# A change to a kernel

A Trainium2 kernel in raw Bass. Each change is traced through the code before it is run; then its result is given, and at the end why.

## The inputs

From the reference program:

~~~python
D_MODEL = 1024
BATCH = 1
SEQ = 256
DEPTH = 2
HEAD_DIM = 64
N_HEADS_DIFF = 4
N_HEADS_FOX = 4
N_HEADS_SB = 4
N_HEADS_DSA = 4
N_IDX_HEADS = 8
IDX_DIM = 64
TOPK_MAX = 256
ROPE_THETA = 500000.0
ROPE_DIM = HEAD_DIM // 4
Q_BLOCK = 128
D_FF = 2816
N_BRANCH = 4
NORM_EPS = 1e-6
SUBLN_EPS = 1e-5
W_DIFF = N_HEADS_DIFF * 2 * HEAD_DIM
W_FOX = N_HEADS_FOX * HEAD_DIM
W_SB = N_HEADS_SB * HEAD_DIM
W_DSA = N_HEADS_DSA * HEAD_DIM
IN_SPLITS = (
    W_DIFF, W_DIFF, W_DIFF,
    W_FOX, W_FOX, W_FOX, N_HEADS_FOX,
    W_SB, W_SB, W_SB,
    W_DSA, W_DSA, W_DSA, N_IDX_HEADS * IDX_DIM, IDX_DIM, N_IDX_HEADS,
)
IN_WIDTH = sum(IN_SPLITS)
DEPTH_2 = 1
CTX_LEN = 256
GRID_W = 64
H_A = 4
DK_A = 128
DV_A = 128
C_A = H_A * DV_A
SHORT_CONV = 5
CHUNK = 64
H_B = 8
N_B = 64
C_B = H_B * N_B
LORA_W = 64
LORA_A = 64
LORA_G = 128
A_COLS = 4 * C_A + 4 * H_A
B_COLS = 3 * C_B + 2 * LORA_W + 2 * LORA_A + LORA_G
IN_COLS = A_COLS + B_COLS + 2 * D_MODEL
N_GROUPS = 4
TOP_K = 2
def setup_inputs(seed=0):
    out = dict(first_inputs(seed))
    for name, value in second_inputs(seed + 1).items():
        if name != "x":
            out[name + "_2"] = value
    return out
def setup_inputs(seed=0):
    import zlib
    import numpy as np
    out = dict(_drawn_inputs(seed))
    spreads = {}
    factors = {'ffn1_norm': 3.379,
     'mix_norm': 2.924,
     'lam_q2': 7.79,
     'lam_k2': 3.192,
     'diff_gain': 5.582,
     'b_gate': 8.0,
     'ffn2_norm': 4.225,
     'ada_b_2': 5.162,
     'norm_mix_g_2': 3.646,
     'gdn_a_log_2': 3.123,
     'gdn_onorm_g_2': 7.61,
     'rwkv_w2_2': 6.528,
     'rwkv_a0_2': 8.0,
     'rwkv_k_k_2': 35.024,
     'rwkv_k_a_2': 4.048,
     'rwkv_lnx_g_2': 64.0,
     'rwkv_lnx_b_2': 64.0,
     'router_grp_b_2': 200.0,
     'router_exp_b_2': 56.832,
     'c_ctx_2': 4.399,
     'norm_ffn_g_2': 8.0,
     'router_grp_2': 4.484,
     'router_exp_2': 4.494,
     'moe_w_gate_2': 4.345,
     'moe_w_up_2': 4.003,
     'moe_w_down_2': 4.021}
    for name, (base, spread) in spreads.items():
        noise = np.random.default_rng([zlib.crc32(name.encode()), seed]).standard_normal(out[name].shape)
        drawn = base * np.exp(spread * noise) if base else spread * noise
        out[name] = __import__('jax').numpy.asarray(drawn.astype(out[name].dtype))
    for name, factor in factors.items():
        out[name] = (out[name] * factor).astype(out[name].dtype)
    return out
~~~

## The kernel

This version passes the check below. Parts that the changes do not touch are left out, as marked.

~~~python
import math
from contextlib import ExitStack
import numpy as np
import concourse.bass as bass
from concourse import mybir
F32 = mybir.dt.float32
F32R = mybir.dt.float32r
I32 = mybir.dt.int32
ALU = mybir.AluOpType
ACT = mybir.ActivationFunctionType
AXX = mybir.AxisListType.X
T = 256
DM = 1024
KD = 8
FF = 2816
NFF = 22
# ... lines 17 to 32 left out
    one = np.ones((128, 128))
# ... lines 34 to 58 left out
SHARED = {name: sem for sem, names in dict(
# ... lines 60 to 68 left out
    unit_k="unit_kk kk_in", gdn_v="neg_a beta_g cumg_out qk_dec q_dec g64 d_in", pad_zero="shift_zero shift_ones low_rank_zero g2 sil_zero", gdn_mask="masked_e masked_l",
    gdn_rows="kb k_dec", inv_0="inv_own", rw_v="bt kt pr bon e1l both yb_v").items() for name in names.split()}
# ... lines 71 to 79 left out
    def did(self, name, *key, by=1):
        count = SHARED.get(name, name)
        self.n[count] = self.n.get(count, 0) + by
        self.value[(name, *key)] = self.n[count]
        return self.sem(name), by
    def at(self, name, *key):
        return self.sem(name), self.known[(name, *key)] if self.known else 1
    def upto(self, name):
        return self.sem(name), self.n[SHARED.get(name, name)]
# ... lines 89 to 91 left out
    def wait_ge(self, sem, value):
        if self.seen.get(id(sem), 0) < value:
            self.engine.wait_ge(sem, value)
            self.seen[id(sem)] = value
# ... lines 96 to 120 left out
O_CST, O_RB, O_XT, O_H, O_VEC, O_SM = 0, 3912, 16200, 18248, 22344, 22728
STAGE = 24024
X_HIGH, X_LOW, W_HIGH, W_LOW = (STAGE + x for x in (12800, 14848, 16896, 23040))
def attention_order():
    order, count = [], {"gate": 0, "third": 0, "run": 0}
# ... lines 126 to 172 left out
def program(nc, A, out, known):
    stack = ExitStack()
    with stack:
        counts = Counts(nc, stack, known)
        did, at, upto = counts.did, counts.at, counts.upto
        PE, DV, AC, PO, SP = (Queue(x) for x in (nc.tensor, nc.vector, nc.scalar, nc.gpsimd, nc.sync))
        V, S, P, M = nc.vector, nc.scalar, nc.gpsimd, nc.tensor
        def sb(name, col, shape, dt=F32):
            return nc.alloc_sbuf_tensor_at(name, [128, *shape], dt, offset=BASE + 4 * col)[:]
        CST = sb("CST", O_CST, [NC])
        RB = sb("RB", O_RB, [NSLOT, 4096])
        XT = sb("XT", O_XT, [KD, T])
        H = sb("H", O_H, [2, KD * T])
        VEC = sb("VEC", O_VEC, [3, 128])
        SM = sb("SM", O_SM, [1300])
# ... lines 188 to 190 left out
        EPS = SM[:, 400:402]
        PS = [stack.enter_context(nc.psum_tensor(f"ps{i}", [128, 512], F32))[:] for i in range(8)]
        bank_at, bank_free, bank_of = {}, [()] * 8, {}
        every_bank = tuple(range(8))
        def bank(product, *readers, among=every_bank):
            n = bank_at.get(among, 0)
            b = among[n % len(among)]
            bank_at[among] = n + 1
            for mark in bank_free[b]:
                PE.wait_ge(*at(*mark))
            bank_free[b] = readers
            bank_of[product] = b
            return PS[b]
        def ps_of(*product):
            return PS[bank_of[product]]
        def view(tensor, col, *dims):
            n = int(np.prod(dims))
            v = tensor[:, col:col + n]
            if len(dims) == 1:
                return v
            names = "abcd"[:len(dims)]
            return v.rearrange(f"p ({' '.join(names)}) -> p {' '.join(names)}",
                               **{c: d for c, d in zip(names[1:], dims[1:])})
        def cst(col, n=128):
            return CST[:, col:col + n]
        ident, ones = cst(C_ID), cst(C_ONE)
        def vec(r):
            return VEC[:, r // 128, r % 128:r % 128 + 1]
        def vec8(r):
            return VEC[:, r // 128, r % 128:r % 128 + 8]
        def mm(o, lhsT, rhs, start, stop):
            return M.matmul(o, lhsT, rhs, start=start, stop=stop, skip_group_check=True)
        def mm3(o, w, x, start, stop):
            (wh, wl), (xh, xl) = w, x
# ... lines 225 to 230 stand in the diff
            for x in (PE, DV, AC, PO):
                for mark in marks:
                    x.wait_ge(*at(*mark))
        jobs, job_no, ring_jobs = [], {}, [0]
        def job(key, fill, free, slot=None):
            job_no[key] = len(jobs)
            if slot is None:
                slot = ring_jobs[0] % NSLOT
                ring_jobs[0] += 1
            jobs.append((fill, free, slot))
        def fill_gu(w, c):
            def f(slot):
                v = slot.rearrange("p (k g n) -> p k g n", k=KD, g=2)
                return [(v[:, :, 0, :], rows(w)[:, :, c:c + 256]),
                        (v[:, :, 1, :], rows(w)[:, :, FF + c:FF + c + 256])]
            return f
        def fill_k(w, k0, nk, c0, nc_):
            def f(slot):
                v = slot[:, 0:nk * nc_].rearrange("p (k n) -> p k n", k=nk)
                return [(v, rows(w)[:, k0:k0 + nk, c0:c0 + nc_])]
            return f
        def fill_by_row(w, nk, c0, nc_):
            def f(slot):
                v = slot[:, 0:nk * nc_].rearrange("p (k n) -> p k n", k=nk)
                return [(v[:, k], rows(w)[:, k, c0:c0 + nc_]) for k in range(nk)]
            return f
        def fill_two(l):
            def f(slot):
                v = slot.rearrange("p (b n) -> p b n", b=2)
                return [(v[:, i, :].rearrange("p (k n) -> p k n", k=2), rows(A[n][l]))
                        for i, n in enumerate(("w_br_b", "w_br_c"))]
            return f
        def fill_e(e):
# ... lines 264 to 279 left out
        def jobs_ffn(f, wgu, wd):
# ... lines 281 to 285 left out
            for g in range(2):
                for i, (k0, nk) in enumerate(((0, 8), (8, 8), (16, 6))):
                    job(("down", f, 3 * g + i), fill_k(wd, k0, nk, 512 * g, 512),
# ... lines 289 to 323 left out
        slots = [RB[:, i, :] for i in range(NSLOT)] + [sb(f"EX{i}", STAGE + c, [4096]) for i, c in enumerate(
            (13568, 17664, 21760, 9472, 4736))] + [sb("EX5", O_H, [4096])]
# ... lines 326 to 349 left out
        class Stream:
            def __init__(self, wh, wl):
                self.wh, self.wl, self.n, self.halves = wh, wl, wh.shape[1], []
                self.high_at = self.low_at = 0
            def pair(self, h):
                _, (_, k, n, _, _) = self.halves[h]
                return tuple(w[:, h % self.n, 0:k * n].rearrange("p (k n) -> p k n", k=k)
                             for w in (self.wh, self.wl))
# ... lines 358 to 366 left out
            def low(self, upto_half):
                while self.low_at < min(upto_half, len(self.halves)):
                    h = self.low_at
                    mark, (key, _, _, of, _) = self.halves[h]
                    hi, lo = self.pair(h)
                    DV.wait_ge(*at("high", *mark))
                    V.tensor_tensor(lo, of(slot_of(*key)), hi.bitcast(F32), ALU.subtract).then_inc(*did("low", *mark))
# ... lines 374 to 388 left out
        def stream(name):
            return Stream(sb("wh" + name, W_HIGH, [3, 2048], F32R), sb("wl" + name, W_LOW, [3, 2048], F32R))
        XN = sb("XN", STAGE, [2, DM])
        LATER = H[:, 1, 1024:2048]
        VR = [sb("VR", STAGE + 2048, [128]), LATER[:, 0:128], LATER[:, 128:256]]
# ... lines 394 to 457 left out
        def enter_act():
            for c in (0, 4):
                AC.wait_ge(*at("turned", "x", c))
                S.activation(XT[:, c:c + 2, :].rearrange("p c n -> p (c n)"), ps_of("turned", "x", c),
                             ACT.Copy).then_inc(*did("x_in_a", c))
        def enter_dve():
            for c in (2, 6):
                DV.wait_ge(*at("turned", "x", c))
                V.tensor_copy(XT[:, c:c + 2, :].rearrange("p c n -> p (c n)"),
# ... lines 467 to 516 left out
            c2 = float(np.float32(TWO_PI - c1))
            c3 = float(np.float32(TWO_PI - c1 - c2))
            for j, shift in ((part, 0.25 * part),):
                DV.wait_ge(*upto("v"))
                if j:
                    DV.wait_ge(*at("sine", j - 1))
                V.tensor_scalar(RR, ANG, 1.0 / TWO_PI, shift, ALU.mult, ALU.add).then_inc(*did("v"))
                DV.wait_ge(*upto("v"))
                V.tensor_copy(KI, RR).then_inc(*did("v"))
                DV.wait_ge(*upto("v"))
                V.tensor_copy(KF, KI).then_inc(*did("v"))
                DV.wait_ge(*upto("v"))
                src = ANG
                for cc in (c1, c2, c3):
                    V.scalar_tensor_tensor(out=RR, in0=KF, scalar=-cc, in1=src, op0=ALU.mult,
                                           op1=ALU.add).then_inc(*did("v"))
                    DV.wait_ge(*upto("v"))
                    src = RR
                V.tensor_scalar(RR, RR, 2.0 * math.pi * shift, 3.14159, ALU.add, ALU.min).then_inc(*did("v"))
                DV.wait_ge(*upto("v"))
                V.tensor_scalar(RR, RR, -3.14159, None, ALU.max).then_inc(*did("angle", j))
        def sum_pe(st, sq, squared, n=KD):
            ps = bank(("sum", st), ("root", st))
            for k in range(n):
                PE.wait_ge(*at(*squared(k)))
                ins = mm(ps[:, 0:T], ones, sq[:, k, :], k == 0, k == n - 1)
            ins.then_inc(*did("sum", st))
        def root_act(st, n, scale, eps, dst):
            AC.wait_ge(*at("sum", st))
            AC.wait_ge(*at("eps"))
            S.activation(dst, ps_of("sum", st)[:, 0:n], ACT.Sqrt, bias=eps, scale=scale).then_inc(*did("root", st))
        def root_dve(st, dst):
            DV.wait_ge(*at("root", st))
            V.reciprocal(dst, dst).then_inc(*did("rstd", st))
# ... lines 551 to 557 stand in the diff
                self.high(k0, n)
                self.square(k0, n)
            def high(self, k0, n):
                for k in range(k0, k0 + n):
                    AC.wait_ge(*at(*self.source(k)))
                    S.activation(self.xh[:, k, :], XT[:, k, :], ACT.Identity, scale=vec(self.g + k)).then_inc(
                        *did("x_high", self.st, k))
            def square(self, k0, n):
                for k in range(k0, k0 + n):
                    S.activation(HA[:, k, :], XT[:, k, :], ACT.Square).then_inc(*did("squared", self.st, k))
            def dve(self, k0, n):
                for k in range(k0, k0 + n):
                    DV.wait_ge(*at("x_high", self.st, k))
                    V.scalar_tensor_tensor(out=self.xl[:, k, :], in0=XT[:, k, :], scalar=vec(self.g + k),
                                           in1=self.xh[:, k, :].bitcast(F32), op0=ALU.mult, op1=ALU.subtract).then_inc(
                        *did("x_low", self.st, k))
                if k0 + n == KD:
                    DV.wait_ge(*at("squared", self.st, KD - 1))
                    V.tensor_tensor(HA[:, 0:4, :], HA[:, 0:4, :], HA[:, 4:8, :], ALU.add).then_inc(*did("squares", self.st, 4))
                    DV.wait_ge(*at("squares", self.st, 4))
                    V.tensor_tensor(HA[:, 0:2, :], HA[:, 0:2, :], HA[:, 2:4, :], ALU.add).then_inc(*did("squares", self.st, 2))
        def split_ffn(f, weights):
            halves = [(("gu", f, 0), KD, 128, lambda s_, i=i: s_.rearrange("p (k n) -> p k n", n=256)[
                :, KD * i:KD * i + KD, 0:128], ("up", f, 0)) for i in range(2)] if f == 0 else []
            for j in range(11):
                for i in range(2):
                    if (f, j, i) == (0, 0, 0):
                        continue
                    halves.append((("gu", f, j), 2 * KD, 128, lambda s_, i=i: s_.rearrange("p (k n) -> p k n", n=256)[
                        :, :, 128 * i:128 * i + 128], ("up", f, 2 * j + i)))
            for j in range(6):
                nk = (8, 8, 6)[j % 3]
                for i in range(2):
                    halves.append((("down", f, j), nk, 256, lambda s_, i=i, nk=nk: s_[:, 0:nk * 512].rearrange(
                        "p (k n) -> p k n", k=nk)[:, :, 256 * i:256 * i + 256], ("down", f, j, i, 1)))
# ... lines 593 to 599 stand in the diff
            def tensor():
                for n in range(NFF):
                    parts = [ws.weights(n)] if n + f else []
                    ps = bank(("up", f, n), ("scaled", f, n))
                    for s in range(2):
                        for k in range(KD):
                            if n + f == 0 and s == 0 and k in (0, 4):
                                parts.append(ws.first(k // 4))
# ... lines 608 to 615 stand in the diff
                    if f == 0 and n in (1, 2):
                        (late_pe if n == 1 else lam_pe)()
                    ada_pe(ada_at(f, n), ada_at(f, n - 1))
                for g2 in range(2):
                    bs = [bank(("down", f, 3 * g2 + 2, i // 2, i % 2), ("added", f, 4 * g2 + i)) for i in range(4)]
                    for j, (k0, nk) in enumerate(((0, 8), (8, 8), (16, 6))):
                        for half in range(2):
                            hi, lo = ws.weights(22 + 2 * (3 * g2 + j) + half)
# ... lines 624 to 632 stand in the diff
                    sv = slot_of("ada", i).rearrange("p (k n) -> p k n", k=KD)
                    PE.wait_ge(*at("sil", f))
                    PE.wait_ge(*landed("ada", i))
                    ps = bank(("ada", i), ("ada_row", i))
                    for half in range(2):
                        for q in range(4):
                            ins = mm(ps[32 * q:32 * q + 32, :], S32[:, 4 * half + q, :], sv[:, 4 * half + q, :], half == 0,
                                     half == 1)
                    ins.then_inc(*did("ada", i))
                if before is not None:
                    ps = bank(("turned", "ada", before), ("mod", before))
                    PE.wait_ge(*at("ada_row", before))
                    for c in range(4):
                        ins = mm(ps[:, 2 * c:2 * c + 2], MR[:, 128 * c:128 * c + 128], cst(C_SEL, 2), True, True)
                    ins.then_inc(*did("turned", "ada", before))
            def ada_dve(i, before):
                if i is not None:
                    if i % 3:
                        DV.wait_ge(*at("turned", "ada", i - 1))
                    DV.wait_ge(*at("ada", i))
                    V.tensor_copy(MR, ps_of("ada", i)).then_inc(*did("ada_row", i))
                if before is not None:
                    DV.wait_ge(*at("turned", "ada", before))
                    V.tensor_tensor(MOD[:, 4 * before:4 * before + 4, :], ps_of("turned", "ada", before)[:, 0:8].rearrange(
                        "p (c s) -> p c s", s=2), VEC[:, 2, 4 * before:4 * before + 4].unsqueeze(2).broadcast_to([128, 4, 2]),
                        ALU.add).then_inc(*did("mod", before))
            def scalar():
                def hidden_high(n):
                    AC.wait_ge(*at("hidden", f, n))
                    S.activation(hh[:, n, :], sil[:, n % 4, 0, :], ACT.Copy).then_inc(*did("hid_high", f, n))
                if f == 0:
                    ws.high(3)
                root_act(st, T, 1.0 / DM, EPS[:, 0:1], RST)
                for n in range(NFF):
# ... lines 667 to 681 left out
                hidden_high(NFF - 1)
# ... lines 683 to 686 left out
                then.act(6, 2)
                ws.high(36)
            def vector():
                def hidden_low(n):
                    DV.wait_ge(*at("hid_high", f, n))
                    V.tensor_tensor(hl[:, n, :], sil[:, n % 4, 0, :], hh[:, n, :].bitcast(F32), ALU.subtract).then_inc(
                        *did("hid_low", f, n))
                if f == 0:
                    ws.low(3)
                root_dve(st, RST)
                DV.wait_ge(*at("rstd", st))
                for n in range(NFF):
                    ws.low(n + 3)
                    DV.wait_ge(*at("up", f, n))
                    if n >= 4:
                        DV.wait_ge(*at("hid_low", f, n - 4))
                    V.tensor_tensor(sil[:, n % 4], ps_of("up", f, n).rearrange("p (s n) -> p s n", s=2),
                                    RST.unsqueeze(1).broadcast_to([128, 2, T]), ALU.mult).then_inc(*did("scaled", f, n))
                    if n:
                        hidden_low(n - 1)
                    if f == 0 and n == 1:
                        late_dve()
                    if f == 0 and n == 3:
                        lam_dve()
                    if f == 0 and n in (4, 6):
                        angle_dve(n // 2 - 2)
                    ada_dve(ada_at(f, n), ada_at(f, n - 1))
                hidden_low(NFF - 1)
                for g2 in range(2):
                    for j in range(3):
                        for half in range(2):
                            ws.low(min(22 + 2 * (3 * g2 + j) + half + 3, 35))
                            if (g2, j, half) == (1, 0, 0):
                                then.dve(0, 4)
                            if j == 2:
                                for i in range(2):
                                    c = 4 * g2 + 2 * half + i
                                    DV.wait_ge(*at("down", f, 3 * g2 + 2, half, i))
                                    V.scalar_tensor_tensor(out=XT[:, c, :],
                                                           in0=ps_of("down", f, 3 * g2 + 2, half, i)[:, 0:T], scalar=0.5,
                                                           in1=XT[:, c, :], op0=ALU.mult,
                                                           op1=ALU.add).then_inc(*did("added", f, c))
                then.dve(4, 4)
                ws.low(36)
            def gpsimd():
                PO.wait_ge(*at("up", f, 0))
                if f == 3:
                    P.dma_start(HB.rearrange("p k n -> p (k n)").rearrange("p (t n) -> p t n", t=2), A["ctx_2"][0].rearrange(
                        "(t p) n -> p t n", p=128)).then_inc(*did("ctx", by=16))
                P.memset(S32, 0.0).then_inc(*did("sil_zero", f))
                for n in range(NFF):
                    PO.wait_ge(*at("silu", f, n))
                    P.tensor_tensor(sil[:, n % 4, 0, :], sil[:, n % 4, 0, :], sil[:, n % 4, 1, :], ALU.mult).then_inc(
                        *did("hidden", f, n))
            tensor()
            scalar()
            vector()
            gpsimd()
        def mixer(l, ws, head, behind, then):
            kept = sb(f"kept{l}", STAGE, [13312])
            PQK, SG = view(kept, 0, 2, NK), view(kept, 0, 32, T)
            VN, YT = view(kept, 8192, 2, 1280), view(kept, 10752, 10, T)
            ST = SM[:, 402:402 + 192]
            forget = [ST[:, 8 * i:8 * i + 8].rearrange("p (t h) -> p t h", t=2) for i in range(5)]
            project(l, PQK, VN, view(kept, 10752, 1024), forget, ws, head)
            attend(l, PQK, SG, VN, YT, ST, forget)
            branches(l, SG, YT, behind, then)
        def split_project(l, weights):
            halves = []
            for gi, (a, bnd) in enumerate(GROUPS):
                n = bnd - a
                for i in range(2):
                    halves.append((("in", l, gi), 4, n, lambda s_, i=i, n=n: s_[:, 4 * n * i:4 * n * i + 4 * n].rearrange(
                        "p (k n) -> p k n", k=4), ("proj", l, gi, i)))
            return Split(f"p{l}", weights, halves)
        def project(l, PQK, VN, TMP, forget, ws, head):
            SPB, FX, FA, FE, _ = forget
            st, g, xh, xl = f"p{l}", R_MX + 8 * l, head.xh, head.xl
            by_row = SM[:, 596:598]
# ... lines 766 to 771 left out
            def out_of(s, lo, hi, t):
                return (VN if s in ISV else PQK)[:, t, AT[s]:AT[s] + hi - lo]
            def tensor():
                for gi, (a, bnd) in enumerate(GROUPS):
                    n = bnd - a
                    bs = [bank(("proj", l, gi, 1, t), (("seg_v", "seg_a")[t], l, gi)) for t in range(2)]
                    for half in range(2):
                        hi, lo = ws.weights(2 * gi + half)
                        for t in range(2):
                            ts_ = slice(128 * t, 128 * t + 128)
                            for i in range(4):
                                k = 4 * half + i
                                PE.wait_ge(*at("x_low", st, k))
                                o_ = bs[t][:, 0:n]
                                mm(o_, xl[:, k, ts_], hi[:, i, :], k == 0, False)
                                mm(o_, xh[:, k, ts_], lo[:, i, :], False, False)
                                ins = mm(o_, xh[:, k, ts_], hi[:, i, :], False, k == KD - 1)
# ... lines 789 to 797 left out
            def scalar():
                ws.high(3)
                root_act(st, T, 1.0 / DM, EPS[:, 0:1], RST)
                for gi in range(len(GROUPS)):
# ... lines 802 to 804 left out
                    for s, lo, hi in evictor(gi, 1)[1]:
                        ins = S.activation(out_of(s, lo, hi, 1), ps_of("proj", l, gi, 1, 1)[:, lo - GROUPS[gi][0]:hi - GROUPS[gi][0]],
# ... lines 807 to 815 left out
            def vector():
# ... lines 817 to 825 left out
                for gi in range(len(GROUPS)):
                    ws.low(min(2 * gi + 5, 2 * len(GROUPS)))
                    DV.wait_ge(*at("proj", l, gi, 1))
                    for s, lo, hi in evictor(gi, 0)[1]:
                        ins = V.tensor_scalar(out_of(s, lo, hi, 0), ps_of("proj", l, gi, 1, 0)[:, lo - GROUPS[gi][0]:hi - GROUPS[gi][0]],
                                              by_row[:, 0:1], None, ALU.mult)
                    ins.then_inc(*did("seg_v", l, gi))
                    if gi == 4:
# ... lines 834 to 836 left out
                        V.tensor_tensor(FX, f, BF[:, 4 * l:4 * l + 4].unsqueeze(1).broadcast_to([128, 2, 4]),
# ... lines 838 to 843 left out
                    if gi == len(GROUPS) - 2:
                        for k in range(KD):
                            V.scalar_tensor_tensor(out=HA[:, k, :], in0=XT[:, k, :], scalar=vec(g + k), in1=RST,
# ... lines 847 to 851 left out
            def rotate(a, nh):
                for t in range(2):
                    x = PQK[:, t, a:a + 64 * nh].rearrange("p (h d) -> p h d", d=64)
                    c8 = COS[:, t, :].unsqueeze(1).broadcast_to([128, nh, 8])
                    s8 = SIN[:, t, :].unsqueeze(1).broadcast_to([128, nh, 8])
# ... lines 857 to 860 left out
                    for i, (lo, tab) in enumerate(((0, c8), (8, s8), (8, c8), (0, s8))):
                        V.tensor_tensor(tv[i], x[:, :, lo:lo + 8], tab, ALU.mult).then_inc(*did("v"))
# ... lines 863 to 868 left out
        def attend(l, PQK, SG, VN, YT, ST, forget):
            ar = sb(f"AT{l}", STAGE + 13312, [13824])
# ... lines 871 to 893 left out
            def head(s, h):
# ... lines 895 to 929 left out
            def tensor():
# ... lines 931 to 945 left out
                for kind, h, phase in order:
# ... lines 947 to 973 left out
                    elif kind in scored and phase == 0:
                        for u in range(2 if kind == "a" else 1):
                            hh = 2 * h + u if kind == "a" else h
                            q, k = head(kind + "q", hh), head(kind + "k", hh)
# ... lines 978 to 980 left out
                            if not fin:
                                col = [SPB[:, t, h:h + 1].broadcast_to([128, 128]) for t in range(2)]
# ... lines 983 to 994 left out
                    elif kind == "c" and phase == 0:
                        q, k = head("cq", h), head("ck", h)
# ... lines 997 to 1102 left out
                        V.tensor_tensor(Z, Z, ps_of("after", l, h)[:, 0:384], ALU.add).then_inc(*did("stuck_in", l, h))
# ... lines 1104 to 1196 left out
        def branches(l, SG, YT, ws, then):
            st = f"b{l}"
            yh, yl = sb(f"mbyh{l}", STAGE + 13312, [4, T], F32R), sb(f"mbyl{l}", STAGE + 8192, [4, T], F32R)
            mh, ml = sb(f"mbmh{l}", STAGE + 2048, [KD, T], F32R), sb(f"mbml{l}", STAGE + 4096, [KD, T], F32R)
            tmp = HA[:, 0:4, :]
            def tensor():
                for br, y0, nk in BEHIND:
# ... lines 1204 to 1208 left out
                    for c in range(KD):
                        if br == 0 and c % 4 == 0:
                            hi, lo = ws.weights(c // 4)
                        ps = bank(("branch", l, br, c), ("weighted", l, br, c))
                        for k in range(nk):
                            if br:
                                ins = mm(ps[:, 0:T], sv[:, k, 128 * c:128 * c + 128], YT[:, y0 + k, :], k == 0, k == nk - 1)
                            else:
                                PE.wait_ge(*at("y_low", l, k))
                                cs = slice(128 * (c % 4), 128 * (c % 4) + 128)
                                ins = mm3(ps[:, 0:T], (hi[:, k, cs], lo[:, k, cs]), (yh[:, k, :], yl[:, k, :]), k == 0,
                                          k == nk - 1)
                        ins.then_inc(*did("branch", l, br, c))
                for c2 in range(4):
                    hi, lo = ws.weights(2 + c2)
                    bs = [bank(("out", l, 2 * c2 + i), ("mixed_in", l, 2 * c2 + i)) for i in range(2)]
                    for ks in (range(5), range(5, KD)):
                        for i in range(2):
                            for k in ks:
                                PE.wait_ge(*at("m_low", l, k))
                                ins = mm3(bs[i][:, 0:T], (hi[:, k, 128 * i:128 * i + 128], lo[:, k, 128 * i:128 * i + 128]),
# ... lines 1230 to 1246 left out
            def vector():
# ... lines 1248 to 1274 left out
                for c in range(KD):
# ... lines 1276 to 1280 left out
                    V.tensor_tensor(XT[:, c, :], XT[:, c, :], ps_of("out", l, c)[:, 0:T], ALU.add).then_inc(
# ... lines 1282 to 1309 left out
        def block2(head):
            ar = sb("AR2", STAGE, [29056])
            def area(col, *dims):
                return view(ar, col, *dims)
            modulate(area, head)
            tail = gdn(area)
            return rwkv(area, *tail)
        class LastHead:
            def __init__(self):
                self.xs, self.xg = sb("x_sq", X_HIGH, [KD, T]), sb("xg_sq", X_LOW, [KD, T])
                self.g2 = SM[:, 940:948]
            def act(self, k0, n):
                AC.wait_ge(*at("up", 3, NFF - 1))
                for c in range(k0, k0 + n, 2):
                    AC.wait_ge(*at("added", 3, c))
                    S.activation(self.xs[:, c, :], XT[:, c, :], ACT.Square).then_inc(*did("squared", "n0", c))
                    S.activation(self.xg[:, c, :], XT[:, c, :], ACT.Square, scale=vec(R_FN + c)).then_inc(
                        *did("squared", "n1", c))
            def dve(self, k0, n):
                if k0 == 0:
                    DV.wait_ge(*at("up", 3, NFF - 1))
                    V.tensor_tensor(self.g2, vec8(R_FN), vec8(R_FN), ALU.mult).then_inc(*did("v"))
                    DV.wait_ge(*upto("v"))
                for c in range(k0 + 1, k0 + n, 2):
                    DV.wait_ge(*at("added", 3, c))
                    V.tensor_tensor(self.xs[:, c, :], XT[:, c, :], XT[:, c, :], ALU.mult).then_inc(
                        *did("squared_v", "n0", c))
                    V.scalar_tensor_tensor(out=self.xg[:, c, :], in0=XT[:, c, :], scalar=self.g2[:, c:c + 1],
                                           in1=XT[:, c, :], op0=ALU.mult, op1=ALU.mult).then_inc(*did("squared_v", "n1", c))
        def modulate(area, head):
            XS, XG = head.xs, head.xg
# ... lines 1341 to 1373 left out
            def vector():
# ... lines 1375 to 1398 left out
                for c in range(KD):
                    V.tensor_tensor(UX[:, c, :], XT[:, c, :], R1, ALU.mult).then_inc(*did("unit_x", "n1", c))
# ... lines 1401 to 1404 left out
                for c in range(KD):
                    V.scalar_tensor_tensor(out=XT[:, c, :], in0=XT[:, c, :], scalar=vec(R_FN + c), in1=R0,
# ... lines 1407 to 1410 left out
        def bc(mat, n):
            return mat.unsqueeze(1).broadcast_to([128, n, 128])
# ... lines 1413 to 1426 left out
        class Inverse64:
# ... lines 1428 to 1430 left out
            def masked(self, lev):
                if self.d is not None:
                    return self.Am, self.AT, cst(C_L64 + 64 * (6 * self.d + lev), 64).unsqueeze(1).broadcast_to([128, 4, 64])
                both = cst(C_L64, 768).rearrange("p (e l n) -> p e l n", e=2, l=6)[:, :, lev, :]
                return (self.Am.rearrange("p (e c) n -> p e c n", e=2), self.AT.rearrange("p (e c) n -> p e c n", e=2),
                        both.unsqueeze(2).broadcast_to([128, 2, 2, 64]))
# ... lines 1437 to 1441 left out
            def base_dve(self):
                DV.wait_ge(*at("level_a", *self.tag, 0))
                V.tensor_tensor(self.Mb, self.Am, cst(C_I64, 64).unsqueeze(1).broadcast_to([128, 4, 64]),
# ... lines 1445 to 1500 left out
                    V.tensor_tensor(self.TX[:, 0], self.TX[:, 0], ps_of("more", *self.tag, lev)[:, 0:256].rearrange(
                        "p (c n) -> p c n", c=4), ALU.add).then_inc(*did("inv", *self.tag, lev))
# ... lines 1503 to 1534 left out
        def gdn(area):
# ... lines 1536 to 1678 left out
            def conv_dve():
                for n in range(12):
# ... lines 1681 to 1692 left out
                    if n == 5:
                        AB = ps_of("ab")[:, 0:64].rearrange("p (t n) -> p t n", t=4)
                        DV.wait_ge(*at("ab"))
                        V.tensor_tensor(GX, AB[:, :, 0:8], DTB.unsqueeze(1).broadcast_to([128, 4, 8]), ALU.add).then_inc(
                            *did("g_in"))
                    if n == 6:
# ... lines 1699 to 1702 left out
                        V.scalar_tensor_tensor(out=GG, in0=GA, scalar=-1.0, in1=ALOG.unsqueeze(1).broadcast_to([128, 4, 8]),
# ... lines 1704 to 1729 left out
            def conv_pool():
                PO.wait_ge(*at("added", 3, 7))
# ... lines 1732 to 1770 left out
            def gates_pe():
                PE.wait_ge(*at("decay"))
                PE.wait_ge(*at("beta"))
                bs = [bank(("re_gate", q), ("g64", q)) for q in range(2)]
                gb = SM[:, 1140:1204].rearrange("p (i t d c e) -> p e d i t c", i=2, t=4, d=2, c=2)
                for q in range(2):
                    rows_q = HALVES[q][0]
                    for p, (own, _) in enumerate(HALVES):
                        o_ = bs[q][own, 0:64].rearrange("p (i s o e c) -> p e o i s c", i=2, s=4, o=2, e=2)
# ... lines 1780 to 1822 left out
            def wide_pe(u):
# ... lines 1824 to 1828 left out
                for c, p, own in columns(4):
                    rows_ = slice(0, 128) if u.lat else own
                    ins = mm(wide[p][rows_, 64 * c:64 * c + 64], G64[own, 0, u.n, c:c + 1].broadcast_to(
# ... lines 1832 to 1842 left out
            def wide_dve(u):
                gc = CUM[:, u.n].unsqueeze(2).broadcast_to([128, 4, 64])
# ... lines 1845 to 1873 left out
            def form_pool(u):
                strict = cst(C_P64, 256).rearrange("p (e i n) -> p e i n", e=2, i=2)[:, :, 0, :].unsqueeze(2).broadcast_to(
# ... lines 1876 to 1881 left out
                P.tensor_tensor(u.E, u.E, G64[:, 1, u.n].unsqueeze(2).broadcast_to([128, 4, 64]), ALU.mult).then_inc(
                    *did("masked_e", u.n))
                if u.lat:
                    PO.wait_ge(*at("exp_g", u.n))
                    d4 = u.D.rearrange("p (e c) n -> p e c n", e=2)
                    P.tensor_tensor(d4, d4, cst(C_Q64, 128).rearrange("p (e n) -> p e n", e=2).unsqueeze(2).broadcast_to(
# ... lines 1888 to 1910 left out
            def scale_pool(u, e):
# ... lines 1912 to 1917 left out
                for dst, src, by in ((u.VB, VP, G64[:, 1, u.n, c2]), (u.KB, KP, BG[:, u.n, c2]),
                                     (u.KD, KP, EX[:, 1, u.n, c2])):
                    ins = P.tensor_tensor(dst[:, c2, :], src[:, u.k[e]], by.unsqueeze(2).broadcast_to([128, 2, 128]),
                                          ALU.mult)
                ins.then_inc(*did("kb", u.n, e))
            def apply_pe(u):
                bs = [bank(("kb_t", u.n, p), ("kb_neg", u.n, p), among=others) for p in range(2)]
                PE.wait_ge(*at("inv", "g", u.n, 5))
                PE.wait_ge(*at("kb", u.n, 1))
                for c, p, own in columns(4):
                    ins = mm(bs[p][:, 64 * c:64 * c + 64], u.KB[own, c, :], u.TX[own, 0, c, :], True, True)
# ... lines 1929 to 1973 left out
            def state_pe(u):
                bs = [bank(("state", u.n, p), ("s", u.n), among=others) for p in range(2)]
                PE.wait_ge(*at("v_out", u.n))
                for c, p, own in columns(4):
                    ins = mm(bs[p][:, 128 * c:128 * c + 128], u.KD[own, c, :], u.VNEW[own, c, :], True, True)
# ... lines 1979 to 2106 left out
            def gated():
# ... lines 2108 to 2110 left out
                V.tensor_tensor(o8, o8, SS.unsqueeze(2).broadcast_to([128, 8, 128]), ALU.mult).then_inc(*did("v"))
# ... lines 2112 to 2114 left out
                V.tensor_tensor(o8, o8, ONG.unsqueeze(1).broadcast_to([128, 8, 128]), ALU.mult).then_inc(*did("v"))
# ... lines 2116 to 2156 left out
        def rwkv(area, tail_pe, tail_act, tail_dve):
# ... lines 2158 to 2180 left out
            def shift_pe():
                for n in range(16):
# ... lines 2183 to 2200 left out
                    if n == 9:
                        PE.wait_ge(*at("o_gated"))
                        bs = [bank(("turned", "o", p), ("o_rows", p)) for p in range(2)]
                        for c in range(2):
                            for k in range(4):
                                for p, (own, _) in enumerate(HALVES):
                                    ins = mm(bs[p][:, 256 * c + 64 * k:256 * c + 64 * k + 64], OA[own, k, c, :],
# ... lines 2208 to 2306 left out
            def shift_pool():
# ... lines 2308 to 2323 left out
                for n in range(15):
# ... lines 2325 to 2330 left out
                    if n == 13:
                        PO.wait_ge(*upto("low_rank"))
                        PO.wait_ge(*at("shift", 13))
                        P.tensor_copy(G2, EARLY[2]).then_inc(*did("g2"))
# ... lines 2335 to 2344 left out
            for i in range(8):
# ... lines 2346 to 2357 left out
                u.both = [SM[:, 1288 + 4 * o:1292 + 4 * o] for o in range(2)]
# ... lines 2359 to 2377 left out
            def pairs_pe(what, i, x):
# ... lines 2379 to 2411 left out
                elif what == "prep" and x == 2:
                    PE.wait_ge(*at("w_sig", i))
                    bs = [bank(("cums", i, p), ("exps", i, p), among=others) for p in range(2)]
                    for c in range(4):
                        for p, (own, _) in enumerate(HALVES):
                            ins = mm(bs[p][:, 128 * c:128 * c + 128].rearrange("p (s n) -> p s n", s=2),
# ... lines 2418 to 2618 left out
            def scan_dve():
                for what, i, x in (piece for together in order for piece in together):
# ... lines 2621 to 2656 left out
                    elif what == "products":
# ... lines 2658 to 2660 left out
                        pair = cst(C_P64 + 128 * u.dr, 64 * u.nr).unsqueeze(1).broadcast_to([128, 4, 64 * u.nr])
# ... lines 2662 to 2672 left out
                    elif what == "solved" and not (u.last and x):
# ... lines 2674 to 2677 left out
                        V.tensor_tensor(u.both[u.dr], u.E1L[:, :, u.q[x]], then.E1L[:, :, u.q[1 - x]],
                                        ALU.mult).then_inc(*did("both", i, x))
# ... lines 2680 to 2689 left out
                    elif what == "state" and not (u.last and x):
                        pv = ps_of("rw_state", i, x)[:, 0:256].rearrange("p (c n) -> p c n", c=4)
                        keep = u.both[u.dr].unsqueeze(2).broadcast_to([128, 4, 64])
                        DV.wait_ge(*at("rw_state", i, x))
                        DV.wait_ge(*at("both", i, x))
# ... lines 2695 to 2727 left out
        def merge(area, Y0, SG1, gate1_pe, gate1_act):
# ... lines 2729 to 2737 left out
            def by_head(v):
                return v.unsqueeze(2).broadcast_to([128, 16, 64])
            def tensor():
                ps = bank(("shifted",), ("rt_bias",))
                for k in range(KD):
                    ins = mm(ps[:, 0:36], MOD[:, 24 + k, 0:1].broadcast_to([128, 128]), RTW[:, k, :], k == 0, k == KD - 1)
# ... lines 2744 to 2756 left out
                PE.wait_ge(*at("g2"))
# ... lines 2758 to 2805 left out
            def vector():
                V.tensor_copy(OWN_IN[:, 0:8], SCL[:, 2, :])
                V.tensor_copy(OWN_IN[:, 8:16], MOD[:, 24:32, 0])
                V.tensor_copy(RST[0:16, 128:256].rearrange("p (c q) -> p c q", c=8),
                              ident[0:16, 0:16].unsqueeze(1).broadcast_to([16, 8, 16]))
# ... lines 2811 to 2826 left out
                V.tensor_tensor(RTW, RTW, SCL[:, 2, :].unsqueeze(2).broadcast_to([128, KD, 36]), ALU.mult).then_inc(
# ... lines 2828 to 2836 left out
                V.tensor_tensor(YA, YA, LG.unsqueeze(1).broadcast_to([128, 4, 256]), ALU.mult).then_inc(*did("v"))
                DV.wait_ge(*upto("v"))
                V.tensor_tensor(YA, YA, LB.unsqueeze(1).broadcast_to([128, 4, 256]), ALU.add)
# ... lines 2840 to 2851 left out
                V.tensor_tensor(own, ps_of("own")[:, 0:128].rearrange("p (a c) -> p a c", c=8),
                                IN_16.unsqueeze(1).broadcast_to([128, 16, 8]), ALU.mult).then_inc(*did("own_out"))
# ... lines 2854 to 2861 left out
                for c in range(KD):
                    DV.wait_ge(*at("out2", c))
                    V.scalar_tensor_tensor(out=XT[:, c, :], in0=ps_of("out2", c)[:, 0:T], scalar=MOD[:, 16 + c, 0:1],
                                           in1=XT[:, c, :], op0=ALU.mult, op1=ALU.add).then_inc(*did("mixed2", c))
# ... lines 2866 to 2896 left out
        class Route:
            def __init__(self):
                ar = sb("AR3", STAGE, [4736])
# ... lines 2900 to 2918 left out
            def pe(self, c):
# ... lines 2920 to 2923 left out
                for t in LAT:
# ... lines 2925 to 2927 left out
                    ins = M.transpose(ps[:, 128 * (c % 4):128 * (c % 4) + 128], XT[:, c, 128 * t:128 * t + 128], ident)
                    if c % 4 == 3:
                        ins.then_inc(*did("turned", "u", t, c - 3))
                for t in LAT:
                    mm(self.ps[:, 36 * t:36 * t + 36], XT[:, c, 128 * t:128 * t + 128], RTW[:, c, :], c + t == 0, False)
# ... lines 2933 to 2938 left out
            def act(self):
                S.activation(self.ms, EPS, ACT.Sqrt).then_inc(*did("spread_root"))
                for c in range(KD):
                    AC.wait_ge(*at("mixed2", c))
                    S.activation(self.XS[:, c, :], XT[:, c, :], ACT.Square).then_inc(*did("squared", "n3", c))
# ... lines 2944 to 2947 left out
            def m5_pe(self):
                for o in range(2):
                    ps = bank(("m5_rows", o), ("m5", o), among=(0, 1, 2))
                    for j in range(4):
                        ins = mm(ps[:, 128 * j:128 * j + 128], MOD[:, 40 + 4 * o + j, 0:1].broadcast_to([128, 128]), ident,
                                 j == 0, j == 3)
                    ins.then_inc(*did("m5_rows", o))
            def rows_pe(self, c):
                for t in LAT:
                    ps = bank(("acc", t, c // 4), among=(4, 5, 6, 7))
                    for j in range(4):
                        ins = mm(ps[:, 128 * j:128 * j + 128], XT[:, c + j, 128 * t:128 * t + 128], ident, j == 0, False)
# ... lines 2960 to 2987 left out
            def places_dve(self):
# ... lines 2989 to 2991 left out
                sel8 = sel.unsqueeze(3).broadcast_to([128, 2, 4, 8])
                def wide(v, n):
                    return v.unsqueeze(2).broadcast_to([128, 2, n])
                def chosen(t, n0, n1):
                    e = 4 * (n1 - n0)
                    return V.tensor_tensor(
                        self.CHOSEN[:, t, n0:n1].rearrange("p n (e s) -> p (n e) s", e=4),
                        CST[:, C_NUM + 1:C_NUM + 33].unsqueeze(1).broadcast_to([128, e, 32]),
                        rank[:, t, 4 * n0:4 * n1].unsqueeze(2).broadcast_to([128, e, 32]), ALU.is_equal)
# ... lines 3001 to 3029 left out
                v2 = m8[:, :, 1:2].broadcast_to([128, 2, 8])
# ... lines 3031 to 3043 left out
                V.tensor_tensor(px, sel8, gt.unsqueeze(2).broadcast_to([128, 2, 4, 8]), ALU.mult).then_inc(*did("picked"))
                V.tensor_tensor(xg, xg, m8[:, :, 0:1].broadcast_to([128, 2, 8]), ALU.subtract).then_inc(*did("expert_in"))
# ... lines 3046 to 3077 left out
                V.tensor_tensor(self.cmb, sel8, xg.unsqueeze(2).broadcast_to([128, 2, 4, 8]), ALU.mult).then_inc(
# ... lines 3079 to 3104 left out
        def gathered(route):
            ar = sb("AR4", STAGE + 25856, [3200])
# ... lines 3107 to 3111 left out
            rows_ = XT.rearrange("p k n -> p (k n)")
# ... lines 3113 to 3118 left out
            def tensor():
# ... lines 3120 to 3147 left out
                def down(n):
# ... lines 3149 to 3188 left out
                for n in range(8):
# ... lines 3190 to 3197 left out
                    down(n)
# ... lines 3199 to 3245 left out
            def vector():
                DV.wait_ge(*at("cw"))
                V.tensor_tensor(CWC, ps_of("cw")[:, 0:32].rearrange("p (n c) -> p n c", n=8),
                                IN_32.unsqueeze(1).broadcast_to([128, 8, 4]), ALU.mult).then_inc(*did("cw_in"))
# ... lines 3250 to 3292 left out
        def dense(route):
            ar = sb("AR5", STAGE + 25856, [3200])
# ... lines 3295 to 3301 left out
            def tensor():
# ... lines 3303 to 3314 left out
                for n in range(8):
                    for c in range(4):
# ... lines 3317 to 3320 left out
                        mm(pc[:, 0:T], ident[0:32, e:e + 1].broadcast_to([32, 128]), cbT[0:32, :], True, True).then_inc(
# ... lines 3322 to 3356 left out
            def vector():
# ... lines 3358 to 3370 left out
                for c in range(KD):
                    V.scalar_tensor_tensor(out=XT[:, c, :], in0=ps_of("all_y", c // 2)[:, T * (c % 2):T * (c % 2) + T],
                                           scalar=MOD[:, 40 + c, 0:1], in1=XT[:, c, :], op0=ALU.mult,
# ... lines 3374 to 3380 left out
        class Finish:
# ... lines 3382 to 3401 left out
            def act(self):
                st = self.st
                S.activation(self.ms, EPS, ACT.Sqrt).then_inc(*did("root", st, 0))
                for c in range(KD):
                    AC.wait_ge(*at("moe_in", c))
                    S.activation(HA[:, c, :], XT[:, c, :], ACT.Identity, scale=vec(R_FG + c)).then_inc(
                        *did("normed", st, c))
                    S.activation(HB[:, c, :], XT[:, c, :], ACT.Square).then_inc(*did("squared", st, c))
# ... lines 3410 to 3447 left out
        head = Head("f0", R_F1, lambda k: ("x_in", k // 2 * 2) if k % 4 > 1 else ("x_in_a", k // 2 * 2))
        ws.high(0)
        AC.wait_ge(*at("vec", 0))
        head.high(0, 4)
        ws.high(1)
        head.high(4, 4)
        head.square(0, KD)
        ws.low(0)
        head.dve(0, 4)
        ws.low(1)
        head.dve(4, 4)
        for layer in range(NL):
            first, second = 2 * layer, 2 * layer + 1
            into_mixer = Head(f"p{layer}", R_MX + 8 * layer, lambda k: ("added", first, k), ("up", first, NFF - 1),
                              ("hid_low", first, NFF - 1))
            projected = split_project(layer, weights)
            ffn(first, ws, head, into_mixer)
            weights = stream(f"{layer + 1}")
            branched, ws = split_branches(layer, weights), split_ffn(second, weights)
            head = Head(f"f{second}", R_F2 + 8 * layer, lambda k: ("mixed_in", layer, k), ("branch", layer, 0, 7),
                        ("merged", layer, 0, 7))
            mixer(layer, projected, into_mixer, branched, head)
            if layer + 1 < NL:
                then = Head(f"f{second + 1}", R_F1 + 8 * (layer + 1), lambda k: ("added", second, k),
                            ("up", second, NFF - 1), ("hid_low", second, NFF - 1))
# ... lines 3473 to 3475 left out
            ffn(second, ws, head, then)
            ws, head = behind, then
# ... lines 3478 to 3500 left out
~~~

## The check

Each version is built for the chip and then run in the instruction-level simulator with its race detector on. The run must end, and the outputs must be finite and agree with the reference within bounds. A version can fail by a data race, a semaphore race, a deadlock, NaN or inf, wrong values, a read of memory that it has not written, or a refusal by the build. The simulator fills memory that was never written with NaN and refuses most reads of bytes that still belong to an earlier tile.

## Change 1, to the kernel above

~~~diff
--- before.py
+++ after.py
@@ -225,6 +225,10 @@
             mm(o, wl, xh, start, False)
             mm(o, wh, xl, False, False)
             return mm(o, wh, xh, False, stop)
+        def mm3_wide(o, w, x, start, stop):
+            (wh, wl), (both, xh) = w, x
+            mm(o, wl, xh, start, False)
+            return mm(o.unsqueeze(1).broadcast_to([128, 2, T]), wh, both, False, stop)
         def rows(x):
             return x.rearrange("(k p) n -> p k n", p=128)
         def everyone(*marks):
@@ -551,7 +555,8 @@
         class Head:
             def __init__(self, st, g, source, *free):
                 self.st, self.g, self.source, self.free = st, g, source, free
-                self.xh, self.xl = sb("xh" + st, X_HIGH, [KD, T], F32R), sb("xl" + st, X_LOW, [KD, T], F32R)
+                self.both = sb("xhl" + st, X_HIGH, [2, KD, T], F32R)
+                self.xh, self.xl = self.both[:, 0], self.both[:, 1]
             def act(self, k0, n):
                 for mark in self.free:
                     AC.wait_ge(*at(*mark))
@@ -593,7 +598,8 @@
             return Split(f"f{f}", weights, halves, 1 if f == 0 else 0)
         def ffn(f, ws, head, then):
             st, xh, xl = f"f{f}", head.xh, head.xl
-            hh, hl = sb(f"hh{f}", STAGE, [NFF, T], F32R), sb(f"hl{f}", STAGE + 5632, [NFF, T], F32R)
+            hhl = sb(f"hhl{f}", STAGE, [2, NFF, T], F32R)
+            hh, hl = hhl[:, 0], hhl[:, 1]
             sil = H[:, 0, :].rearrange("p (q s n) -> p q s n", q=4, s=2)
             S32 = sb(f"S32{f}", STAGE + 11264, [KD, 32])
             MR = sb(f"MR{f}", STAGE + 11520, [512])
@@ -608,8 +614,8 @@
                             hi, lo = parts[k // 4 if n + f == 0 else 0]
                             j = 2 * k + s if n + f else 2 * (k % 4) + s
                             PE.wait_ge(*at("x_low", st, k))
-                            ins = mm3(ps[:, s * T:(s + 1) * T], (hi[:, j, :], lo[:, j, :]),
-                                      (xh[:, k, :], xl[:, k, :]), k == 0, k == KD - 1)
+                            ins = mm3_wide(ps[:, s * T:(s + 1) * T], (hi[:, j, :], lo[:, j, :]),
+                                           (head.both[:, :, k, :], xh[:, k, :]), k == 0, k == KD - 1)
                     ins.then_inc(*did("up", f, n))
                     if n == 0:
                         sum_pe(st, HA, lambda k: ("squares", st, 2), 2)
@@ -624,9 +630,9 @@
                             for i in range(2):
                                 for k in range(nk):
                                     PE.wait_ge(*at("hid_low", f, k0 + k))
-                                    ins = mm3(bs[2 * half + i][:, 0:T],
-                                              (hi[:, k, 128 * i:128 * i + 128], lo[:, k, 128 * i:128 * i + 128]),
-                                              (hh[:, k0 + k, :], hl[:, k0 + k, :]), k0 + k == 0, k0 + k == NFF - 1)
+                                    ins = mm3_wide(bs[2 * half + i][:, 0:T],
+                                                   (hi[:, k, 128 * i:128 * i + 128], lo[:, k, 128 * i:128 * i + 128]),
+                                                   (hhl[:, :, k0 + k, :], hh[:, k0 + k, :]), k0 + k == 0, k0 + k == NFF - 1)
                                 ins.then_inc(*did("down", f, 3 * g2 + j, half, i))
             def ada_pe(i, before):
                 if i is not None:
~~~

### Trace

1. The hunks in diff order.
 - `mm3_wide` is added. It issues one 256-column matmul `wl` by `xh`, then one matmul of `wh` by a two-part moving operand, with output `o.unsqueeze(1).broadcast_to([128, 2, T])`.
 - `Head` allocates one tensor `xhl{st}` of [2, KD, T] at `X_HIGH`. `xh` and `xl` become its two views.
 - `ffn` allocates `hhl{f}` of [2, NFF, T] at `STAGE`, with `hh` and `hl` as views.
 - The up products call `mm3_wide` on `ps[:, s*T:(s+1)*T]`.
 - The down products call it on `bs[2 * half + i][:, 0:T]`. No semaphore line changes.

2. Do the merged tensors keep the old addresses? `X_HIGH = STAGE + 12800` and `X_LOW = STAGE + 14848` differ by 2048 columns, and KD*T = 8*256 = 2048. So `both[:, 1]` starts exactly at the old `X_LOW`, and the tensor ends at STAGE + 16896, which is `W_HIGH`. For the hidden values NFF*T = 22*256 = 5632, so `hhl[:, 1]` starts at STAGE + 5632 and ends at STAGE + 11264, where `S32` starts. The layout is unchanged byte for byte.

3. Who writes under the new names? `self.xh[:, k, :]` is written by `S.activation` and `self.xl[:, k, :]` by `V.scalar_tensor_tensor`, both through views of `both`. `hh[:, n, :]` and `hl[:, n, :]` are written in `hidden_high` and `hidden_low` the same way. The dtype remains F32R, so the `.bitcast(F32)` reads still have the old shapes.

4. Does every head given to `ffn` have `.both`? The printed calls pass `head`, which is `Head("f0", ...)`, then `Head(f"f{second}", ...)`, then `then`, another `Head`. `LastHead` has no `both`. It has `act` and `dve`, waits on `("added", 3, c)`, and `modulate` reads its `xs` and `xg`, so it serves as the follower of ffn 3. Its construction is in lines left out. `modulate` reads neither `xh` nor `both`.

5. Is the wide read ordered after both writers? For f=0, n=0, k=0, PE waits `at("x_low", st, 0)`. DVE reached that increment after `DV.wait_ge(*at("x_high", self.st, 0))`, so both xh[0] and xl[0] have landed. For k=3 the access is two runs: columns 768 to 1023 and 2816 to 3071. For k=7 they are 1792 to 2047 and 3840 to 4095. The intervening columns are not named, so `x_high` writes for other k do not meet this read.

6. Down side: for k0+k = 0, 11 and 21, PE waits `at("hid_low", f, k0 + k)`, whose DVE instruction followed `at("hid_high", f, n)`. Run starts for 21 are column 5376 in each half, both ending inside the tensor. The first matmul reads `hh` after the same wait. Reuse of the buffers also remains tied to `("up", ...)` marks or to later products. Matmuls complete in program order according to the Trainium skill's TensorE page, so the last instruction's increment still covers all earlier ones.

7. Operand shapes. Up: moving `head.both[:, :, k, :]` is [128, 2, 256], 512 elements, the moving maximum on the TensorE page. The stationary `hi[:, j, :]` is [128, 128]. The output view counts 2*256 = 512 elements but names only 256 distinct fp32, 1024 bytes, inside one 2 KiB bank. For s=1 it covers columns 256 to 511, inside the bank too. Partition dim 0 has the tensor's own step; only a later dim has step 0. No printed rule refuses such an output, and the Trainium skill does not state that a matmul output may repeat an element.

8. Bits. At k=0 the `wl` matmul has start set, clears the bank's bits and sets those of its 256 columns. The wide matmul has start False and therefore meets set bits. At s=1, k=0 the start clears the bits of s=0 as well, but s=0 has had its last product (k=7) by then, and its data stays. The group logic holds for separate writes.

9. What does the wide matmul compute at k=0? Index 0 of the added dim yields wh·xh and index 1 yields wh·xl, both addressed to the same `o[p, n]`. The desired result needs two additions into one element within one instruction. If output elements are applied one after another, the element gets wl·xh + wh·xh + wh·xl. If the instruction reads the old output once, adds all 512 results and stores them, the repeated address keeps only the last, index 1.

10. The second reading by numbers: each k would keep wl·xh + wh·xl, and wh·xh, the full-size product, would be lost. Since `lo` and `xl` are residues of rounding, the surviving terms are a small fraction of the product. `up` would be close to zero against the true value, as would `down`, in all four ffn calls. The values stay finite, since no division depends on them alone.

11. Which reading applies? The PSUM page gives accumulation as a rule per element, and the TensorE page streams one column per cycle, which favours sequential adds on silicon. Neither page measures an output naming an element twice in one matmul. The nearest documented relative is a DMA with a repeated destination under accumulate-add, where additions are lost; that is another unit and proves nothing here. An instruction-level model commonly evaluates a whole product against one reading of the old output. No printed line in the kernel settles it: every other matmul output seen names each element once.

12. Remaining places. `project` uses `head.xh` and `head.xl` with [128, 8, 256] views, unchanged. `mm3` remains for `branches`, with separate tensors. The `bank(...)` sequence and evacuation marks are untouched, so no new bank overlap or wait cycle appears.

13. Weighing: addresses, ordering, bits and sizes close. The one risky new access is the step-0 output `o.unsqueeze(1).broadcast_to([128, 2, T])`. It is harmless if adds are sequential, and drops the main term if the instruction adds against one snapshot. A build refusal is a lesser possibility. The forecast leans narrowly to finite wrong values, with a pass nearly as likely.

Verdict before the run: it gives wrong values (chance of passing: 43 in 100).

### Result

The version was refused by the build.

~~~text
AssertionError: Matmult output 0 (ps5): the access pattern [[512, 128], [0, 2], [1, 256]] ([step, count] pairs, steps in elements) names some elements more than once. No semaphore wait can go between two writes of one instruction, and bass does not define which of them stays (an accumulating DMA loses additions). Name each element once, or split the instruction into several, each waiting for the one before to complete.
  line 747, in ffn: tensor()
  line 617, in tensor: ins = mm3_wide(ps[:, s * T:(s + 1) * T], (hi[:, j, :], lo[:, j, :]),
  line 231, in mm3_wide: return mm(o.unsqueeze(1).broadcast_to([128, 2, T]), wh, both, False, stop)
  line 222, in mm: return M.matmul(o, lhsT, rhs, start=start, stop=stop, skip_group_check=True)
~~~

## Why change 1 failed

Another version passed the same check. Against the failing version (the hunks that bear on the fault; one other is left out):

~~~diff
--- before.py
+++ after.py
@@ -225,10 +225,9 @@
             mm(o, wl, xh, start, False)
             mm(o, wh, xl, False, False)
             return mm(o, wh, xh, False, stop)
-        def mm3_wide(o, w, x, start, stop):
-            (wh, wl), (both, xh) = w, x
-            mm(o, wl, xh, start, False)
-            return mm(o.unsqueeze(1).broadcast_to([128, 2, T]), wh, both, False, stop)
+        def mm3_beside(o, w, both, start, stop):
+            mm(o, w[0], both, start, False)
+            return mm(o[:, 0], w[1], both[:, 0], False, stop)
         def rows(x):
             return x.rearrange("(k p) n -> p k n", p=128)
         def everyone(*marks):
@@ -614,8 +612,8 @@
                             hi, lo = parts[k // 4 if n + f == 0 else 0]
                             j = 2 * k + s if n + f else 2 * (k % 4) + s
                             PE.wait_ge(*at("x_low", st, k))
-                            ins = mm3_wide(ps[:, s * T:(s + 1) * T], (hi[:, j, :], lo[:, j, :]),
-                                           (head.both[:, :, k, :], xh[:, k, :]), k == 0, k == KD - 1)
+                            ins = mm3(ps[:, s * T:(s + 1) * T], (hi[:, j, :], lo[:, j, :]),
+                                      (xh[:, k, :], xl[:, k, :]), k == 0, k == KD - 1)
                     ins.then_inc(*did("up", f, n))
                     if n == 0:
                         sum_pe(st, HA, lambda k: ("squares", st, 2), 2)
@@ -630,9 +628,9 @@
                             for i in range(2):
                                 for k in range(nk):
                                     PE.wait_ge(*at("hid_low", f, k0 + k))
-                                    ins = mm3_wide(bs[2 * half + i][:, 0:T],
-                                                   (hi[:, k, 128 * i:128 * i + 128], lo[:, k, 128 * i:128 * i + 128]),
-                                                   (hhl[:, :, k0 + k, :], hh[:, k0 + k, :]), k0 + k == 0, k0 + k == NFF - 1)
+                                    ins = mm3_beside(bs[2 * half + i].rearrange("p (s n) -> p s n", s=2),
+                                                     (hi[:, k, 128 * i:128 * i + 128], lo[:, k, 128 * i:128 * i + 128]),
+                                                     hhl[:, :, k0 + k, :], k0 + k == 0, k0 + k == NFF - 1)
                                 ins.then_inc(*did("down", f, 3 * g2 + j, half, i))
             def ada_pe(i, before):
                 if i is not None:
@@ -727,11 +725,13 @@
                             if j == 2:
                                 for i in range(2):
                                     c = 4 * g2 + 2 * half + i
+                                    ps = ps_of("down", f, 3 * g2 + 2, half, i)
                                     DV.wait_ge(*at("down", f, 3 * g2 + 2, half, i))
-                                    V.scalar_tensor_tensor(out=XT[:, c, :],
-                                                           in0=ps_of("down", f, 3 * g2 + 2, half, i)[:, 0:T], scalar=0.5,
-                                                           in1=XT[:, c, :], op0=ALU.mult,
-                                                           op1=ALU.add).then_inc(*did("added", f, c))
+                                    V.scalar_tensor_tensor(out=XT[:, c, :], in0=ps[:, T:2 * T], scalar=0.5, in1=XT[:, c, :],
+                                                           op0=ALU.mult, op1=ALU.add).then_inc(*did("v"))
+                                    DV.wait_ge(*upto("v"))
+                                    V.scalar_tensor_tensor(out=XT[:, c, :], in0=ps[:, 0:T], scalar=0.5, in1=XT[:, c, :],
+                                                           op0=ALU.mult, op1=ALU.add).then_inc(*did("added", f, c))
                 then.dve(4, 4)
                 ws.low(36)
             def gpsimd():
~~~

`mm3_wide` passes `o.unsqueeze(1).broadcast_to([128, 2, T])` to `mm` as the output. For `ps[:, s * T:(s + 1) * T]` this gives `[[512, 128], [0, 2], [1, 256]]`: per partition 512 writes name only 256 distinct fp32 elements, each twice. Index 0 of the step-0 dim carries wh·xh and index 1 carries wh·xl, and both are meant to add into one element. The build refuses an output that names an element more than once, since no wait can go between two writes of one instruction and their result is not defined. That rule comes from the message. The traceback names the up products. The down products build the same output through the same helper, so they would presumably be refused too (not run).

The repair cures it. `mm3_beside` writes the two parts to distinct halves of a bank, `bs[2 * half + i].rearrange("p (s n) -> p s n", s=2)`, 512 different elements, and adds wl·hh to `o[:, 0]` only. The vector code then adds `ps[:, T:2 * T]` and `ps[:, 0:T]` into `XT`, with `DV.wait_ge(*upto("v"))` between. The up products return to `mm3`: there the two `s` halves already fill the bank's 512 columns.

On a chip. The build refuses this version, so no program exists and nothing reaches a chip.

The trace in hindsight. Step 7 counted 512 named against 256 distinct elements, which is the fault itself, then closed on "No printed rule refuses such an output". The absence of a rule was taken as near-permission, and step 13 kept the refusal only as "a lesser possibility". Steps 9 to 11 went on to ask what the repeated output would compute. Step 11 leaned on "An instruction-level model commonly evaluates a whole product against one reading of the old output", which nothing printed supports, and the loss in step 10 follows only from that guess.

Step 11 also set aside the DMA page's row on a destination that names an element more than once. It covers another unit, but its reason, that no semaphore wait can go between two writes of one DMA, is the one the message gives for an instruction. Together with the literal step 0 in `broadcast_to`, and with every other visible matmul output naming each element once, it pointed to a refusal. The address, range and ordering counts in steps 2, 5 and 6 recount correctly.

To carry over. When a change broadcasts or otherwise expands the output of a matmul, compare the elements its access pattern counts with the distinct ones. If a step of 0 has a count above 1, the build refuses it, even where the writes are meant to accumulate.
